# A change to a kernel

A Trainium2 kernel in raw Bass. Each change is traced through the code before it is run; then its result is given, and at the end why.

## The inputs

From the reference program:

~~~python
D_MODEL = 1024
BATCH = 1
SEQ = 256
DEPTH = 2
DEC_BATCH = 8
DEC_SEQ = 8
PAST_LEN = 2048
PAGE_SIZE = 128
N_A_LAYERS = DEPTH // 2
N_B_LAYERS = DEPTH - N_A_LAYERS
D_FF = 2816
CONV_W = 31
N_HEADS = 16
HEAD_DIM = D_MODEL // N_HEADS
N_KV = 4
GROUP = N_HEADS // N_KV
CMP_STRIDE = 16
L_CMP = 2 * CMP_STRIDE
CMP_HID = 128
SEL_BLK = 64
N_SELECT = 16
WINDOW = 512
W_BLK = 128
N_BAND = WINDOW // W_BLK + 1
SEL_QBLK = 16
N_KV_ROWS = 6
N_PAGED = 4
EPS = 1e-6
NEG = -1e30
FORCE = 1e9
F32 = jnp.float32
kernel_name = 'yoco_conformer_conv_nsa_step'
_drawn_inputs = setup_inputs
def setup_inputs(seed: int = 0) -> dict:
    key = jax.random.key(seed)
    ks = jax.random.split(key, 32)
    n_pages = PAST_LEN // PAGE_SIZE
    n_pool = (5 * DEC_BATCH * n_pages) // 4
    wbuf = min(WINDOW, PAST_LEN)
    def nrm(i, shape, scale=1.0):
        return jax.random.normal(ks[i], shape, F32) * scale
    page_table = jax.random.permutation(ks[3], n_pool)[:DEC_BATCH * n_pages]
    page_table = page_table.reshape(DEC_BATCH, n_pages).astype(jnp.int32)
    return {
        'x_prompt': nrm(0, (BATCH, SEQ, D_MODEL)),
        'x_sample': nrm(1, (DEC_BATCH, DEC_SEQ, D_MODEL)),
        'cache_kv': nrm(2, (n_pool, PAGE_SIZE, N_PAGED, N_KV, HEAD_DIM)),
        'page_table': page_table,
        'state_kv_win': nrm(4, (DEC_BATCH, wbuf, N_KV_ROWS - N_PAGED, N_KV, HEAD_DIM)),
        'state_conv': nrm(5, (N_A_LAYERS, DEC_BATCH, CONV_W - 1, D_MODEL), 0.5),
        'norm_g': 1.0 + nrm(6, (DEPTH, 3, D_MODEL), 0.02),
        'w_ff_in': nrm(7, (DEPTH, 2, D_MODEL, 2 * D_FF), D_MODEL ** -0.5),
        'w_ff_out': nrm(8, (DEPTH, 2, D_FF, D_MODEL), D_FF ** -0.5),
        'w_pw1': nrm(9, (N_A_LAYERS, D_MODEL, 2 * D_MODEL), D_MODEL ** -0.5),
        'w_dw': nrm(10, (N_A_LAYERS, CONV_W, D_MODEL), CONV_W ** -0.5),
        'b_dw': nrm(11, (N_A_LAYERS, D_MODEL), 0.01),
        'ln_g': 1.0 + nrm(12, (N_A_LAYERS, D_MODEL), 0.02),
        'ln_b': nrm(13, (N_A_LAYERS, D_MODEL), 0.01),
        'w_pw2': nrm(14, (N_A_LAYERS, D_MODEL, D_MODEL), D_MODEL ** -0.5),
        'g_kv': 1.0 + nrm(15, (D_MODEL,), 0.02),
        'w_kv': nrm(16, (D_MODEL, N_KV_ROWS * N_KV * HEAD_DIM), D_MODEL ** -0.5),
        'w_cmp1': nrm(17, (2, L_CMP, HEAD_DIM, CMP_HID), (L_CMP * HEAD_DIM) ** -0.5),
        'b_cmp1': nrm(18, (2, CMP_HID), 0.01),
        'w_cmp2': nrm(19, (2, CMP_HID, HEAD_DIM), CMP_HID ** -0.5),
        'b_cmp2': nrm(20, (2, HEAD_DIM), 0.01),
        'pe_cmp': nrm(21, (2, L_CMP, HEAD_DIM), 0.1),
        'w_qg': nrm(22, (N_B_LAYERS, D_MODEL, N_HEADS * HEAD_DIM + 3 * N_HEADS), D_MODEL ** -0.5),
        'w_o': nrm(23, (N_B_LAYERS, N_HEADS * HEAD_DIM, D_MODEL), (N_HEADS * HEAD_DIM) ** -0.5),
        'g_final': 1.0 + nrm(24, (D_MODEL,), 0.02),
    }
def setup_inputs(seed=0):
    import zlib
    import numpy as np
    out = dict(_drawn_inputs(seed))
    spreads = {}
    factors = {'b_dw': 4.247,
     'ln_g': 4.234,
     'ln_b': 8.0,
     'g_kv': 8.276,
     'b_cmp1': 59.328,
     'b_cmp2': 35.039,
     'g_final': 8.031,
     'pe_cmp': 6.192}
    for name, (base, spread) in spreads.items():
        noise = np.random.default_rng([zlib.crc32(name.encode()), seed]).standard_normal(out[name].shape)
        drawn = base * np.exp(spread * noise) if base else spread * noise
        out[name] = __import__('jax').numpy.asarray(drawn.astype(out[name].dtype))
    for name, factor in factors.items():
        out[name] = (out[name] * factor).astype(out[name].dtype)
    return out
~~~

## The kernel

This version passes the check below. Parts that the changes do not touch are left out, as marked.

~~~python
from contextlib import ExitStack
import numpy as np
import concourse.bass as bass
from concourse import mybir
from concourse.alu_op_type import AluOpType as ALU
ACT = mybir.ActivationFunctionType
F32 = mybir.dt.float32
F32R = mybir.dt.float32r
I32 = mybir.dt.int32
AX_X = mybir.AxisListType.X
P = 128
D = 1024
KT = D // P
SEQ = 256
NB = 8
NQ = 8
TS = NB * NQ
T = SEQ + TS
FF = 2816
FT = FF // P
TAPS = 31
# ... lines 22 to 30 left out
CS = 16
NCH = PAST // CS
NCP = SEQ // CS
# ... lines 34 to 48 left out
V_B1, V_B2, V_PE, V_ROWS = 88, 90, 91, 123
S_SEL, S_NEW, S_WIN, S_WNEW, S_CMP = 0, PAST, PAST + TS, PAST + TS + WIN, PAST + 2 * TS + WIN
S_COLS = S_CMP + P
CREDIT = 2
# ... lines 53 to 96 left out
class Phase:
    def __init__(self, n, dmas, cols, before):
        self.n, self.dmas, self.cols = n, dmas, cols
        self.base = before.end if before else 0
        self.loaded0 = before.loaded0 + 16 * before.dmas * before.n // 2 if before else 0
        self.end = self.base + n
    def upto(self, i, u, ahead=0):
        return i * 2 + (self.base + 2 * ahead + u + 1)
    def loaded(self, i, ahead=0):
        return i * (16 * self.dmas) + (self.loaded0 + 16 * self.dmas * (ahead + 1))
def slab_phases():
    up, down = (FT, 2, 2 * D), (2 * KT, 1, FT // 2 * P)
    wide = 2 * D
# ... lines 110 to 112 left out
    phases, last = {}, None
    for name, shape in order:
        last = phases[name] = Phase(*shape, last)
    return phases
class Seen:
    def __init__(self):
        self.n = {}
    def __getitem__(self, sem):
        return self.n.get(sem.name, 0)
    def add(self, sem, k=1):
        self.n[sem.name] = self[sem] + k
        return self[sem]
    def wait(self, eng, sem, k=1):
        eng.wait_ge(sem, self.add(sem, k))
def program(nc, ins, outs, where):
    with ExitStack() as ctx:
        def sb(name, *shape, dt=F32):
            return ctx.enter_context(nc.sbuf_tensor(name, list(shape), dt))
# ... lines 131 to 134 left out
        def sem(name):
            return ctx.enter_context(nc.semaphore(name))
        const = sb("const", P, where["sel_bias"][0])
        xT = sb("xT", P, KT, T)
        W = sb("W", P, 2, 2 * D)
        SF, SR = both("S", 8 * D)
        HF, HR = both("H", 2 * KT * T)
        GF, GR = both("G", 14968)
# ... lines 143 to 148 left out
        kT = sb("kT", P, 2, 2, T)
        w2 = sb("w2", P, 2, HD)
# ... lines 151 to 164 stand in the diff
        ptabf = sb("ptabf", P, NB)
        ptrow = sb("ptrow", 1, P, dt=I32)
# ... lines 167 to 174 left out
        PSA = ctx.enter_context(nc.psum_tensor("PSA", [P, 8, 512], F32))
        PS = [PSA[:, i, :] for i in range(8)]
# ... lines 177 to 179 left out
        ident, meanm = cn("ident"), cn("mean")
# ... lines 181 to 183 left out
        def area(a, at, *shape):
            n = int(np.prod(shape))
            names = "abcd"[:len(shape)]
            return a[:, at:at + n].rearrange(f"p ({' '.join(names)}) -> p {' '.join(names)}",
                                             **dict(zip(names, shape))) if len(shape) > 1 else a[:, at:at + n]
# ... lines 189 to 200 left out
        RAW, HI, LO = range(3)
        hR = [area(HR, p * KT * T, KT, T) for p in range(2)]
# ... lines 203 to 209 stand in the diff
        rowsf = rows[:, :, :, :].rearrange("p t c d -> p (t c d)")
        convS = rowsf[0:TS, 0:D]
        convP = rowsf[0:HIST, D:2 * D]
        hist = rowsf[0:120, 0:2 * D].rearrange("p (h d) -> p h d", h=2)
        vr = rowsf[:, 2 * D:2 * D + 3 * P]
        STG = [area(GF, 4720 + u * 4096, 8, 512) for u in range(2)]
# ... lines 216 to 222 stand in the diff
        pages = [area(GF, u * 4096, NPAGE, 256) for u in range(2)]
        kpg, vpg = pages
        STGp = [area(GF, u * 4096, 8, 512) for u in range(2)]
        qT = area(GF, 8192, KT, T)
        w1p = area(GF, 8192 + KT * T, 2, 16, P)
# ... lines 228 to 231 left out
        S = area(SF, 4096, S_COLS)
# ... lines 233 to 237 left out
        SP_ = area(SF, 4104, 4, 528)
        PTp = area(SF, 4104 + 4 * 528, 2, 5, P)
# ... lines 240 to 248 stand in the diff
            win_stored attn_in
            kt_turned kt_out0 kt_out1 s_scores s_biased c_max c_exp c_scaled imp_sum imp_sumout imp_ready
# ... lines 251 to 254 left out
        gathered = [sem("gathered0"), sem("gathered1")]
# ... lines 256 to 258 left out
        win_used = [sem("win_used0"), sem("win_used1")]
# ... lines 260 to 264 left out
        def load_pages(eng, b, c, page, used, loaded):
            eng.wait_ge(used, b + 1)
            eng.sem_inc(m["passed"], 1)
            for k in range(NPAGE):
                n = eng.value_load(ptrow[0:1, bass.ds(b * NPAGE + k, 1)], min_val=0, max_val=NPOOL - 1)
# ... lines 270 to 278 stand in the diff
            def ffn_up(layer, j):
                wi = ins["w_ff_in"][layer, j].rearrange("(k p) (h n) -> p k h n", p=P, h=2)
# ... lines 281 to 294 left out
            first, rest = slice(0, 2 * P), slice(2 * P, const.shape[1])
# ... lines 296 to 336 left out
            slabs("pw1", pw1)
            sp.wait_ge(m["lo_ready"], PH["pw1"].end + CREDIT)
# ... lines 339 to 350 stand in the diff
            wq = ins["w_qg"][0].rearrange("(k p) n -> p k n", p=P)
            def queries(i, u):
# ... lines 353 to 370 left out
            def load_keys(i, off):
                b, u = i * 2 + off, off % 2
                load_pages(sp, b, 2, kpg, K_used, K_loaded)
                sp.wait_ge(win_used[u], i + (off // 2 + 1))
                sp.sem_inc(m["passed"], 1)
                sp.dma_start(W[:, u, :], ins["state_kv_win"].rearrange("b (p r) c g d -> b p (r c g d)", r=WR)
                             [bass.ds(b, 1)].rearrange("a p c -> p (a c)")).then_inc(win_loaded[u], 16)
            load_keys(0, 0)
            with sp.Fori(0, NB // 2 - 1) as i:
# ... lines 380 to 393 stand in the diff
            pool.memset(eps[:, :], EPS).then_inc(m["pool_step"], 1)
            pool.memset(ones[:, :], 1.0).then_inc(m["pool_step"], 1)
            pool.memset(HF[:, 0:1], 0.0).then_inc(m["pool_step"], 1)
            pool.wait_ge(m["idx_ready"], 1)
            pool.wait_ge(m["evac_done"], OUTS_DOWN00 + CREDIT)
# ... lines 399 to 405 left out
                    pool.sem_inc(m["passed"], 1)
# ... lines 407 to 441 left out
        def pe_program(pe):
            seen = Seen()
# ... lines 444 to 446 left out
            def product(out, w, x, start, stop):
                pe.matmul(out, w[0], x[0], start=start, stop=False)
                pe.matmul(out, w[0], x[1], start=False, stop=False)
                return pe.matmul(out, w[1], x[0], start=False, stop=stop)
            def slabs(name, work, own_outs=True, first=None):
                ph, o = PH[name], outs_[0]
                def pair_of_slabs(i, first=None):
                    for u in range(2):
                        pe.wait_ge(m["lo_ready"], ph.upto(i, u) + CREDIT)
                        if own_outs:
                            pe.wait_ge(m["evac_done"], i * 2 + (o + u + 1))
                        work(i, u, first if u == 0 else None).then_inc(m["slab_used"], 1)
                pair_of_slabs(0, first)
                with pe.Fori(1, ph.n // 2) as i:
                    pair_of_slabs(i)
                outs_[0] += ph.n
# ... lines 463 to 478 left out
            def down(name):
                ph, o = PH[name], outs_[0]
# ... lines 481 to 497 left out
            def kv(i, u, first):
                for t, (at, n) in enumerate(TOK_TILES):
                    out = PS[2 * u][:, t * 256:t * 256 + 256] if t < 2 else PS[2 * u + 1][0:n, 0:256]
                    for k in range(KT):
                        if first and t == 0:
                            first(k)
# ... lines 504 to 512 stand in the diff
            def ffn(name, steps):
                if steps:
                    channel_mean((m["x_step"], steps))
# ... lines 516 to 545 stand in the diff
                    n = self.n
                    pe.wait_ge(m["gelu_ready"], b * 2 + 1)
# ... lines 548 to 552 left out
                    pe.wait_ge(m["gelu_ready"], b * 2 + 2)
                    for g in range(NKV):
                        out = PS[1][0:n, g * HD:g * HD + HD]
# ... lines 556 to 576 stand in the diff
            pe.wait_ge(m["consts_loaded"], 16)
            pe.wait_ge(m["x_loaded"], 32)
# ... lines 579 to 603 left out
            pe.wait_ge(m["vnew_ready"], 1)
            for k in range(KT):
                b, c = k // 4, (k % 4) * P
                pe.transpose(PS[b][0:TS, c:c + P], vnew[:, k, :], ident)
# ... lines 608 to 628 stand in the diff
            slabs("kv", kv, first=rows_in())
            pe.wait_ge(m["evac_done"], outs_[0] + CREDIT)
# ... lines 631 to 651 left out
            pe.matmul(PS[7][:, 0:3 * TS], cn("head_rows", NH), gsig[:, :], start=True, stop=True) \
# ... lines 653 to 660 stand in the diff
            for q in range(2):
                def unit(z, back, w):
                    return z * 4 + (16 * q + w + 1 - 4 * back)
                def scores(z, w):
# ... lines 665 to 671 left out
                    X, Y = PS[2 * (w % 2)], PS[2 * (w % 2) + 1]
# ... lines 673 to 727 left out
                pe.sem_inc(m["passed"], 1)
# ... lines 729 to 811 left out
            seen.wait(pe, m["h_ready"], 1)
            for g in range(6):
                t, h = g // 2, g % 2
                at, n = TOK_TILES[t]
                for k in range(4):
                    mm = pe.transpose(PS[g][0:n, k * P:k * P + P], oT[:, 4 * h + k, at:at + n], ident)
# ... lines 818 to 825 stand in the diff
                act.activation(flat_slab[u][HI][:, 0:ph.cols], flat_slab[u][RAW][:, 0:ph.cols], ACT.Copy) \
                    .then_inc(m["hi_ready"], 1)
            def slabs(name, after, work=None):
                ph = PH[name]
                with act.Fori(0, ph.n // 2 - 1) as i:
                    for u in range(2):
                        if work:
                            work(i, u)
                        split(ph, i, u, 1)
                for u in range(2):
                    if work:
                        work(ph.n // 2 - 1, u)
                    if after:
                        split(PH[after], 0, u)
# ... lines 840 to 850 left out
            def rows_hi():
                for k in range(KT):
                    seen.wait(act, m["h_raw"])
                    act.activation(hR[0][:, k, :], tmp[:, k % 4, :], ACT.Copy).then_inc(m["h_hi"], 1)
            def ffn(name, after):
                rows_hi()
# ... lines 857 to 864 stand in the diff
                        self.loaded(b, t // 8)
# ... lines 866 to 881 stand in the diff
                        act.activation(hgel[:, c, 0:4 * self.n], PS[(7, 4)[c]][:, 0:4 * self.n], ACT.Gelu_apprx_tanh,
                                       bias=cst[:, c:c + 1]).then_inc(m["gelu_ready"], 1)
                def results(self, b):
                    n = self.n
                    act.wait_ge(m["kv_ready"], b * 2 + 1)
                    act.activation(self.kout(b), PS[0][:, 0:2 * n].rearrange("p (q n) -> p q n", q=2), ACT.Identity,
                                   bias=vecs[:, V_B2:V_B2 + 1]).then_inc(m["kv_out"], 1)
                    act.wait_ge(m["kv_ready"], b * 2 + 2)
# ... lines 890 to 900 stand in the diff
                            self.relay(after, t - 14)
                        if t in (6, 14):
                            act.wait_ge(m["rl_ready"], b * 16 + (8 + 8 * (t // 14)))
                            act.sem_inc(half_used[t // 14], 1)
                        if t == 1 and last is not None:
                            self.gelus(last)
# ... lines 907 to 913 stand in the diff
            for u in range(2):
                act.sem_inc(half_used[u], CREDIT_H)
            for k in range(KT):
                act.wait_ge(m["turned"], k + 1)
                act.activation(xT[:, k, :], PS[k][:, 0:T], ACT.Copy).then_inc(m["turned_out"], 1)
# ... lines 919 to 940 left out
            act.wait_ge(m["conv_turned"], 1)
            for h in range(2):
                act.activation(convS[:, 512 * h:512 * h + 512], PS[h][0:TS, :], ACT.Copy).then_inc(m["conv_rows"], 1)
                act.activation(convP[:, 512 * h:512 * h + 512], PS[2 + h][0:HIST, :], ACT.Copy) \
                    .then_inc(m["conv_rows"], 1)
# ... lines 946 to 966 stand in the diff
            cached.relay(0, 1)
            cached.batch(0, after=1)
# ... lines 969 to 983 stand in the diff
            for k in range(KT):
                if k < KT - 1:
# ... lines 986 to 991 stand in the diff
            root()
            rows_hi()
            slabs("kv", "up10")
            for i in range(4):
                act.wait_ge(m["kT_turned"], i + 1)
                act.activation(kT[:, i // 2, i % 2, :], PS[4 + i][:, 0:T], ACT.Copy).then_inc(m["kT_out"], 1)
# ... lines 998 to 1002 left out
            act.activation(gateP[:, :, :], PS[5][:, 0:96].rearrange("p (t n) -> p t n", t=2), ACT.Sigmoid) \
# ... lines 1004 to 1013 stand in the diff
            prompt.batch(NB)
            prompt.end(NB)
# ... lines 1016 to 1076 left out
            def batch_out(b):
                act.wait_ge(m["o_ready"], b + 1)
                act.activation(osb, PS[7][:, 0:256], ACT.Copy).then_inc(m["o_copied"], 1)
            batch_scores(0, None)
            with act.Fori(0, NB - 1) as b:
                batch_scores(b + 1, b)
# ... lines 1083 to 1095 stand in the diff
            root()
        def dve_program(dve):
            seen = Seen()
            steps = [0, 0]
            def did(ins):
                steps[1] += 1
                return ins.then_inc(m["dve_step"], 1)
            def settle():
                dve.wait_ge(m["dve_step"], steps[0] + steps[1])
            def low(u, upto, cols):
                dve.wait_ge(m["hi_ready"], upto)
                raw, hi, lo = [x[:, 0:cols] for x in flat_slab[u]]
                dve.tensor_tensor(lo, raw, hi, ALU.subtract).then_inc(m["lo_ready"], 1)
            def slabs(name, after, work):
                ph = PH[name]
                def one(i, u, nxt, ahead):
                    dve.wait_ge(m["slab_used"], ph.upto(i, u) + CREDIT)
                    work(i, u)
                    if nxt:
                        low(u, nxt.upto(i if ahead else 0, u, ahead), nxt.cols)
                with dve.Fori(0, ph.n // 2 - 1) as i:
                    for u in range(2):
                        one(i, u, ph, 1)
                for u in range(2):
                    one(ph.n // 2 - 1, u, PH[after] if after else None, 0)
                outs_[0] += ph.n
# ... lines 1122 to 1124 left out
                dve.tensor_tensor(tmp[:, 2 + slot, :], x, x, ALU.mult).then_inc(m["x_step"], 1)
                dve.wait_ge(m["x_step"], step + 1)
                dve.tensor_tensor(stat[:, 0, :], stat[:, 0, :], tmp[:, 2 + slot, :], ALU.add).then_inc(m["x_step"], 1)
            def down(name, after):
                ph, o, x0 = PH[name], outs_[0], x_steps[0]
                def tile(i, u, last=False):
# ... lines 1131 to 1133 left out
                    split = not last or after
# ... lines 1135 to 1138 left out
                    dve.scalar_tensor_tensor(x, PS[2 * u][:, 0:T], 0.5, x, ALU.mult, ALU.add).then_inc(m["evac_done"], 1)
# ... lines 1140 to 1156 left out
                    dve.tensor_tensor(t, PS[2 * u + 1][:, 0:T], tmp[:, u, :], ALU.mult).then_inc(m["gate_step"], 1)
                    dve.wait_ge(m["gate_step"], i * 4 + (g0 + 2 * u + 1))
                    dve.tensor_copy(hi, t).then_inc(m["gate_step"], 1)
                    dve.wait_ge(m["gate_step"], i * 4 + (g0 + 2 * u + 2))
                    dve.tensor_tensor(lo, t, hi, ALU.subtract).then_inc(m["evac_done"], 1)
# ... lines 1162 to 1168 left out
                    dve.tensor_tensor(x, PSA[:, 2 * u:2 * u + 2, 0:T], x, ALU.add).then_inc(m["evac_done"], 1)
# ... lines 1170 to 1180 left out
            def rows_lo(k, src):
                seen.wait(dve, m["h_hi"])
                dve.tensor_tensor(hR[1][:, k, :], src, hR[0][:, k, :], ALU.subtract).then_inc(m["h_ready"], 1)
# ... lines 1184 to 1234 left out
                dve.memset(x[:, :, :, 4 * P:4 * P + 2].bitcast(F32), 0.0)
            dve.wait_ge(m["evac_done"], outs_[0] + CREDIT)
# ... lines 1237 to 1247 stand in the diff
                        lambda tap: fullS[:, k, :, bass.ds(tap, NQ)])
            for k in range(KT):
                o1, i1, o2, i2 = conv_tiles(k)
# ... lines 1251 to 1283 stand in the diff
            dve.wait_ge(m["conv_stored"], 16 * (NB + 1))
            ffn("01", V_NORM + 16, "kv")
# ... lines 1286 to 1297 left out
            def queries(i, u):
                dve.tensor_scalar(qT[:, bass.ds(i * 4 + 2 * u, 2), :], PSA[:, 2 * u:2 * u + 2, 0:T], QSCALE, None,
                                  ALU.mult).then_inc(m["evac_done"], 1)
# ... lines 1301 to 1310 stand in the diff
            settle()
            dve.tensor_reduce(gateS[:, :, :], gm, AX_X, ALU.add).then_inc(m["gate_out"], 1)
            dve.wait_ge(m["kv_out"], 2 * (NB + 1))
# ... lines 1314 to 1396 left out
            def batch_scores(b):
# ... lines 1398 to 1435 left out
                def chunk(c):
                    dve.wait_ge(m["s_scores"], b * 6 + (c + 1))
                    at = 512 * (c - 1)
                    dst, bias = (S[:, at:at + 512], selb[:, at:at + 512]) if c < 5 else \
# ... lines 1440 to 1445 left out
                dve.sem_inc(m["passed"], 1)
                did(dve.max(out=top8[:, 0, :], in_=imp[:, 0, :]))
                settle()
                dve.sem_inc(m["passed"], 1)
# ... lines 1450 to 1452 left out
                dve.sem_inc(m["passed"], 1)
                did(dve.max(out=top8[:, 1, :], in_=imp[:, 1, :]))
                settle()
                dve.sem_inc(m["passed"], 1)
# ... lines 1457 to 1481 left out
            def batch_out(b):
                dve.wait_ge(m["o_turned"], b + 1)
                ob = PS[4][:, 256:512]
                for q in range(2):
                    for g in range(2):
# ... lines 1487 to 1490 left out
                        if q:
                            s.then_inc(m["o_out"], 1)
            batch_scores(0)
# ... lines 1494 to 1507 stand in the diff
            root()
            for k in range(KT):
# ... lines 1510 to 1536 left out
def kernel(**inputs):
# ... lines 1538 to 1541 left out
    arrays, ins = {}, {}
    for name, a in {**inputs, "const": table}.items():
        a = np.ascontiguousarray(a)
        arrays[f"in_{name}"] = a
        ins[name] = nc.dram_tensor(f"in_{name}", a.shape, mybir.dt.from_np(a.dtype), kind="ExternalInput").ap()
# ... lines 1547 to 1550 left out
~~~

## The check

Each version is built for the chip and then run in the instruction-level simulator with its race detector on. The run must end, and the outputs must be finite and agree with the reference within bounds. A version can fail by a data race, a semaphore race, a deadlock, NaN or inf, wrong values, a read of memory that it has not written, or a refusal by the build. The simulator fills memory that was never written with NaN and refuses most reads of bytes that still belong to an earlier tile.

## Change 1, to the kernel above

~~~diff
--- before.py
+++ after.py
@@ -151,14 +151,12 @@
         b2v = sb("b2v", 1, 256)
         ones = sb("ones", 1, P)
         wg = sb("wg", P, KT, 48)
-        neg_ident = sb("neg_ident", P, P, dt=F32R)
-        pes = sb("pes", P, 32, 2, dt=F32R)
         wgh, wgl = sb("wgh", P, KT, 48, dt=F32R), sb("wgl", P, KT, 48, dt=F32R)
         vecs = sb("vecs", P, V_ROWS)
         wdw = sb("wdw", P, TAPS * KT)
         cst, cst_part = sb("cst", P, 2), sb("cst_part", P, 2)
         eps = sb("eps", P, 1)
-        warm = sb("warm", P, 1)
+        warm = sb("warm", P, 32)
         stat = sb("stat", P, 3, T)
         tmp = sb("tmp", P, 4, T)
         ptab = sb("ptab", P, NB, dt=I32)
@@ -203,7 +201,6 @@
         gR = [area(GR, p * FT * T, FT, T) for p in range(2)]
         oT = area(HF, KT * T, KT, T)
         csum = oT
-        sq = area(HF, 0, KT, T)
         xin = area(GF, 0, 3, D)
         full = area(GF, 0, KT, FULL_W)
         fullS = full[:, :, PROMPT_W:].rearrange("p k (b r) -> p k b r", b=NB)
@@ -216,7 +213,7 @@
         w1 = W[:, :, :].rearrange("p c (j h) -> p c j h", h=P)
         w1s = [area(SR, part * 4096, 2, 16, P) for part in range(2)]
         RTs = area(HR, 0, 2, 2, 514), area(GR, 12912, 2, 2, 514)
-        RTp = area(HR, 0, 2, 2, 66), area(HR, KT * T, 2, 2, 66)
+        RTp = area(HF, 0, 2, 2, 66)
         hgel = area(W[:, 1, :], 0, 2, 512)
         RL = area(W[:, 1, :], 1024, 2, 512)
         vnew = stat[:, :, :].rearrange("p a t -> p (a t)")[:, 0:KT * TS].rearrange("p (k t) -> p k t", k=KT)
@@ -240,9 +237,9 @@
         qsl = area(SF, 4104 + 4 * 528 + 1280, 2, 256)
         yout = area(SF, 0, 3, D)
         PH = slab_phases()
-        names = """hi_ready lo_ready x_step gate_step h_raw h_hi w1_loaded w1p_loaded w1_high w1_low rt_high rt_low wg_hi cst_ready passed kv_stored conv_stored consts_loaded vecs_loaded x_loaded misc_loaded hist_loaded slab_used evac_done act_glu
+        names = """hi_ready lo_ready x_step gate_step h_raw h_hi w1_loaded w1p_loaded w1_high w1_low rt_high wg_hi cst_ready passed kv_stored conv_stored consts_loaded vecs_loaded x_loaded misc_loaded hist_loaded slab_used evac_done act_glu
             turned turned_out sq_ready ssum_ready mean_ready std_ready rstd_ready h_ready setup_done
-            conv_step conv_init hist_out cen_ready idx_ready slot_ready rt_turned rt_ready rl_ready vnew_ready z_ready gelu_ready
+            conv_step ln_step hist_out cen_ready idx_ready slot_ready rt_turned rt_ready rl_ready vnew_ready z_ready gelu_ready
             kv_ready kv_out conv_turned conv_rows stored kT_turned kT_out prow_loaded q_ready
             gate_logits gate_sig gate_spread gate_out gate_mul dve_step
             qsl_ready p_scores p_biased p_max p_exp p_scaled p_turned p_PT p_out o_evac oP_turned oP_out
@@ -270,9 +267,14 @@
                 src = cache[bass.ds(n, 1), :, c, :, :].rearrange("a t g d -> t (a g d)")
                 eng.dma_start(page[:, k, :], src).then_inc(loaded, 16)
         def sp_program(sp):
-            def slabs(name, load):
+            def slabs(name, load, first=None):
                 ph = PH[name]
-                with sp.Fori(0, ph.n // 2) as i:
+                if first:
+                    for u in range(2):
+                        for sem_, n in first[u]:
+                            sp.wait_ge(sem_, n)
+                        load(0, u)
+                with sp.Fori(1 if first else 0, ph.n // 2) as i:
                     for u in range(2):
                         sp.wait_ge(m["lo_ready"], ph.upto(i, u))
                         load(i, u)
@@ -339,12 +341,12 @@
             for c in range(2):
                 sp.dma_start(w1[:, c, :, :], ins["w_cmp1"][c].rearrange("(j s) d h -> (s d) j h", s=2)) \
                   .then_inc(m["w1_loaded"], 16)
-            sp.wait_ge(m["kv_out"], 2 * NB)
             def wide(src):
                 def load(i, u):
                     sp.dma_start(W256[u][RAW], src[:, :, bass.ds(i * 512 + u * 256, 256)]).then_inc(slab_loaded[u], 16)
                 return load
-            slabs("pw2", wide(ins["w_pw2"][0].rearrange("(k p) n -> p k n", p=P)))
+            slabs("pw2", wide(ins["w_pw2"][0].rearrange("(k p) n -> p k n", p=P)),
+                  first=[[(m["w1_low"], 2), (m["cst_ready"], 2)], [(m["kv_out"], 2 * NB)]])
             ffn(0, 1)
             slabs("kv", wide(ins["w_kv"].rearrange("(k p) n -> p k n", p=P)))
             ffn(1, 0)
@@ -380,14 +382,13 @@
                 for u in range(2):
                     load_keys(i, u + 1)
             load_keys(NB // 2 - 1, 1)
-            sp.wait_ge(m["o_out"], 2 * NB)
             wo = ins["w_o"][0].rearrange("(q g z d) n -> q g d z n", q=2, g=2, z=NZ)
             def out_proj(i, u):
                 for q in range(2):
                     for g in range(2):
                         sp.dma_start(W256[u][RAW][g * HD:g * HD + HD, q * NZ:q * NZ + NZ, :],
                                      wo[q, g, :, :, bass.ds(i * 512 + u * 256, 256)]).then_inc(slab_loaded[u], 16)
-            slabs("o", out_proj)
+            slabs("o", out_proj, first=[[(win_used[u], 1 + NB // 2)] for u in range(2)])
             ffn(1, 1)
         CREDIT_H = 1
         def pool_program(pool):
@@ -504,9 +505,9 @@
                         mm = product(out, [x[:, k, at:at + n] for x in hR], [W256[u][p][:, k, :] for p in (HI, LO)],
                                      k == 0, k == KT - 1)
                 return mm
-            def channel_mean(ready):
+            def channel_mean(ready, bank=4):
                 seen.wait(pe, *ready)
-                pe.matmul(PS[4][:, 0:T], meanm, stat[:, 0, :], start=True, stop=True).then_inc(m["mean_ready"], 1)
+                pe.matmul(PS[bank][:, 0:T], meanm, stat[:, 0, :], start=True, stop=True).then_inc(m["mean_ready"], 1)
             def rows_in():
                 n = seen.add(m["h_ready"], KT) - KT
                 return lambda k: pe.wait_ge(m["h_ready"], n + k + 1)
@@ -516,30 +517,27 @@
                 slabs("up" + name, gated, first=rows_in())
                 down("down" + name)
             class Compression:
-                def __init__(self, n, RT):
-                    self.n, self.RT = n, RT
+                def __init__(self, n, layer):
+                    self.n, self.layer = n, layer
                 def turn(self, b, t):
                     n, c = self.n, t % 2
                     pe.wait_ge(m["rt_ready"], b * 16 + (t + 1))
                     pe.wait_ge(m["rl_ready"], b * 16 + (t + 1))
                     for g in range(NKV):
-                        tr = pe.matmul(PS[5 + c][:, g * n:g * n + n], RL[0:n, c, g * P:g * P + P], ident[0:n, 0:n],
-                                       start=g == 0, stop=g == 3, is_transpose=True)
+                        tr = pe.transpose(PS[5 + c][:, g * n:g * n + n], RL[0:n, c, g * P:g * P + P], ident[0:n, 0:n])
                     tr.then_inc(m["rt_turned"], 1)
-                def low_part(self, b, t):
-                    n, j, c = self.n, t // 2, t % 2
-                    pe.wait_ge(m["rt_high"], b * 16 + (t + 1))
-                    pe.matmul(PS[5 + c][:, 0:4 * n], neg_ident[:, :], self.RT[0][:, j % 2, c, 0:4 * n], start=False,
-                              stop=True, skip_group_check=True).then_inc(m["rt_low"], 1)
                 def first_layer(self, b, t):
                     n, j, c = self.n, t // 2, t % 2
                     pe.wait_ge(m["rt_ready"], b * 16 + (t + 1 + CREDIT))
-                    if t < 2 and not (isinstance(b, int) and b == 0):
-                        pe.wait_ge(m["gelu_ready"], b * 2 + (c - 1))
+                    if t < 2:
+                        if isinstance(b, int) and b == 0:
+                            pe.wait_ge(m["w1_low"], 2)
+                        else:
+                            pe.wait_ge(m["gelu_ready"], b * 2 + (c - 1))
                     z = PS[(7, 4)[c]][:, 0:4 * n]
                     for h in range(2):
-                        mm = product(z, [w[:, c, 8 * h + j, :] for w in w1s],
-                                     [x[:, j % 2, c, h:4 * n + h] for x in self.RT], t < 2 and h == 0, j == 7 and h == 1)
+                        mm = self.layer(z, c, 8 * h + j, lambda x: x[:, j % 2, c, h:4 * n + h], t < 2 and h == 0,
+                                        j == 7 and h == 1)
                     if t >= 14:
                         mm.then_inc(m["z_ready"], 1)
                 def second_layer(self, b):
@@ -556,21 +554,18 @@
                         pe.matmul(out, ones[0:1, 0:n], b2v[0:1, g * HD:g * HD + HD], start=True, stop=False)
                         mm = pe.matmul(out, hgel[:, 1, g * n:g * n + n], w2[:, 1, :], start=False, stop=True)
                     mm.then_inc(m["kv_ready"], 1)
-                def batch(self, b, last=None):
+                def batch(self, b, last=None, at12=None):
                     for t in range(16):
                         self.turn(b, t)
-                        if t:
-                            self.low_part(b, t - 1)
-                        elif last is not None:
-                            self.low_part(last, 15)
                         if t > 1:
                             self.first_layer(b, t - 2)
                         elif last is not None:
                             self.first_layer(last, 14 + t)
                         if t == 4 and last is not None:
                             self.second_layer(last)
+                        if t == 12 and at12:
+                            at12()
                 def end(self, b):
-                    self.low_part(b, 15)
                     self.first_layer(b, 14)
                     self.first_layer(b, 15)
                     self.second_layer(b)
@@ -608,21 +603,22 @@
                 mm = pe.transpose(PS[2 + b][0:HIST, c:c + P], full[:, k, PROMPT_W - HIST:PROMPT_W], ident)
             mm.then_inc(m["conv_turned"], 1)
             pe.wait_ge(m["conv_rows"], 4)
-            pe.wait_ge(m["w1_low"], 1)
-            pe.wait_ge(m["misc_loaded"], 16 * 7)
+            pe.wait_ge(m["w1_loaded"], 32)
             for c in range(2):
                 for j in range(16):
-                    for part in range(2):
-                        mm = pe.matmul(PS[3][:, 2 * c:2 * c + 2], w1s[part][:, c, j, :], pes[:, 16 * c + j, :],
-                                       start=j == 0 and part == 0, stop=j == 15 and part == 1)
+                    mm = pe.matmul(PS[3][:, c:c + 1], w1[:, c, j, :], vecs[:, V_PE + 16 * c + j:V_PE + 16 * c + j + 1],
+                                   start=j == 0, stop=j == 15)
             mm.then_inc(m["turned"], 1)
-            cached = Compression(P, RTs)
+            pe.wait_ge(m["cst_ready"], 2)
+            pe.wait_ge(m["misc_loaded"], 16 * 7)
+            cached = Compression(P, lambda z, c, j, rows_, start, stop: product(
+                z, [w[:, c, j, :] for w in w1s], [rows_(x) for x in RTs], start, stop))
             cached.batch(0)
-            with pe.Fori(0, NB - 1) as b:
+            with pe.Fori(0, NB - 2) as b:
                 cached.batch(b + 1, b)
+            cached.batch(NB - 1, NB - 2, lambda: channel_mean((m["ssum_ready"], 1), 3))
             cached.end(NB - 1)
-            channel_mean((m["ssum_ready"], 1))
-            channel_mean((m["ssum_ready"], 1))
+            channel_mean((m["ln_step"], KT))
             slabs("pw2", pair, first=rows_in())
             ffn("01", SQ)
             channel_mean((m["x_step"], SQ))
@@ -653,8 +649,9 @@
                 .then_inc(m["gate_spread"], 1)
             pe.wait_ge(m["evac_done"], outs_[0] + CREDIT)
             pe.wait_ge(m["gate_out"], 1)
-            pe.wait_ge(m["w1_low"], 2)
-            prompt = Compression(NCP, RTp)
+            pe.wait_ge(m["w1p_loaded"], 32)
+            prompt = Compression(NCP, lambda z, c, j, rows_, start, stop: pe.matmul(
+                z, w1p[:, c, j, :], rows_(RTp), start=start, stop=stop))
             prompt.batch(NB)
             prompt.end(NB)
             pe.wait_ge(m["kv_out"], 2 * (NB + 1))
@@ -818,8 +815,10 @@
                 mm.then_inc(m["y_turned"], 1)
         def act_program(act):
             seen = Seen()
+            warmed = [0]
             def warm_up(func):
-                act.activation(warm[:, :], eps[:, :], func)
+                act.activation(warm[:, warmed[0]:warmed[0] + 1], eps[:, :], func)
+                warmed[0] += 1
             def split(ph, i, u, ahead=0):
                 act.wait_ge(slab_loaded[u], ph.loaded(i, ahead))
                 act.wait_ge(m["slab_used"], ph.upto(i, u, ahead))
@@ -857,8 +856,9 @@
                 glu("up" + name, "down" + name, 0, ACT.Silu)
                 slabs("down" + name, after)
             class Compression:
-                def __init__(self, n, RT, halves, loaded, kout, vout):
-                    self.n, self.RT, self.halves, self.loaded, self.kout, self.vout = n, RT, halves, loaded, kout, vout
+                def __init__(self, n, RT, out_sem, halves, loaded, kout, vout):
+                    self.n, self.RT, self.out_sem, self.halves, self.loaded = n, RT, out_sem, halves, loaded
+                    self.kout, self.vout = kout, vout
                 def relay(self, b, t):
                     n, j, c = self.n, t // 2, t % 2
                     if t % 8 == 0:
@@ -866,16 +866,11 @@
                     src = self.halves[j // 4][0:n, 2 * (j % 4):2 * (j % 4) + 2, c * 256:c * 256 + 256]
                     act.activation(RL[0:n, c, :].rearrange("p (g s d) -> p s g d", g=NKV, s=2),
                                    src.rearrange("p s (g d) -> p s g d", g=NKV), ACT.Copy).then_inc(m["rl_ready"], 1)
-                def high_part(self, b, t):
+                def turned_out(self, b, t):
                     n, j, c = self.n, t // 2, t % 2
                     act.wait_ge(m["rt_turned"], b * 16 + (t + 1))
-                    act.activation(self.RT[0][:, j % 2, c, 0:4 * n], PS[5 + c][:, 0:4 * n], ACT.Copy) \
-                        .then_inc(m["rt_high"], 1)
-                def low_part(self, b, t):
-                    n, j, c = self.n, t // 2, t % 2
-                    act.wait_ge(m["rt_low"], b * 16 + (t + 1))
-                    act.activation(self.RT[1][:, j % 2, c, 0:4 * n], PS[5 + c][:, 0:4 * n], ACT.Copy) \
-                        .then_inc(m["rt_ready"], 1)
+                    act.activation(self.RT[:, j % 2, c, 0:4 * n], PS[5 + c][:, 0:4 * n], ACT.Copy) \
+                        .then_inc(self.out_sem, 1)
                 def gelus(self, b):
                     for c in range(2):
                         act.wait_ge(m["z_ready"], b * 2 + (c + 1))
@@ -890,11 +885,7 @@
                     act.activation(self.vout(b), PS[1][0:n, 0:256], ACT.Copy).then_inc(m["kv_out"], 1)
                 def batch(self, b, last=None, after=None):
                     for t in range(16):
-                        self.high_part(b, t)
-                        if t:
-                            self.low_part(b, t - 1)
-                        elif last is not None:
-                            self.low_part(last, 15)
+                        self.turned_out(b, t)
                         if t < 14:
                             self.relay(b, t + 2)
                         elif after is not None:
@@ -907,7 +898,6 @@
                         if t == 6 and last is not None:
                             self.results(last)
                 def end(self, b):
-                    self.low_part(b, 15)
                     self.gelus(b)
                     self.results(b)
             act.sem_inc(m["rt_ready"], CREDIT)
@@ -946,21 +936,16 @@
             act.wait_ge(m["misc_loaded"], 16 * 7)
             act.activation(wgh[:, :, :], wg[:, :, :], ACT.Copy).then_inc(m["wg_hi"], 1)
             act.wait_ge(m["w1_loaded"], 32)
-            for c in range(2):
+            for c in (1, 0):
                 act.activation(w1s[0][:, c, :, :], w1[:, c, :, :], ACT.Copy).then_inc(m["w1_high"], 1)
-            act.activation(pes[:, :, 0], vecs[:, V_PE:V_PE + 32], ACT.Copy)
-            act.activation(neg_ident[:, :], ident, ACT.Copy, scale=-1.0).then_inc(m["w1_high"], 1)
             act.wait_ge(m["turned"], KT + 8)
             for c in range(2):
-                act.activation(cst_part[:, c:c + 1], PS[3][:, 2 * c:2 * c + 1], ACT.Identity,
+                act.activation(cst[:, c:c + 1], PS[3][:, c:c + 1], ACT.Identity,
                                bias=vecs[:, V_B1 + c:V_B1 + c + 1]).then_inc(m["cst_ready"], 1)
-                act.wait_ge(m["cst_ready"], 2 * c + 1)
-                act.activation(cst[:, c:c + 1], PS[3][:, 2 * c + 1:2 * c + 2], ACT.Identity,
-                               bias=cst_part[:, c:c + 1]) \
-                    .then_inc(m["cst_ready"], 1)
-            act.wait_ge(m["cst_ready"], 4)
+            act.wait_ge(m["cst_ready"], 2)
+            act.wait_ge(m["w1_low"], 1)
             warm_up(ACT.Gelu_apprx_tanh)
-            cached = Compression(P, RTs, STG, lambda b, u: act.wait_ge(gathered[u], b * 128 + 128),
+            cached = Compression(P, RTs[0], m["rt_high"], STG, lambda b, u: act.wait_ge(gathered[u], b * 128 + 128),
                                  lambda b: kcT[:, bass.ds(b, 1), :, :].rearrange("p a q n -> p (a q) n"),
                                  lambda b: vc[:, bass.ds(b, 1), :].rearrange("p a n -> p (a n)"))
             cached.relay(0, 0)
@@ -969,15 +954,19 @@
             with act.Fori(0, NB - 2) as b:
                 cached.batch(b + 1, b, b + 2)
             cached.batch(NB - 1, NB - 2)
-            cached.end(NB - 1)
             seen.wait(act, m["mean_ready"])
-            seen.wait(act, m["cen_ready"])
-            act.activation(sq[:, :, :], csum[:, :, :], ACT.Square).then_inc(m["sq_ready"], 1)
-            for u in range(2):
-                split(PH["pw2"], 0, u)
+            cached.gelus(NB - 1)
+            split(PH["pw2"], 0, 0)
+            cached.results(NB - 1)
+            for k in range(KT):
+                seen.wait(act, m["cen_ready"])
+                if k >= 4:
+                    act.wait_ge(m["ln_step"], k - 3)
+                act.activation(tmp[:, k % 4, :], csum[:, k, :], ACT.Square).then_inc(m["sq_ready"], 1)
             root()
-            seen.wait(act, m["cen_ready"])
+            warm_up(ACT.Silu)
             def silu(k):
+                seen.wait(act, m["cen_ready"])
                 act.activation(csum[:, k, :], csum[:, k, :], ACT.Silu, scale=vecs[:, V_LNG + k:V_LNG + k + 1],
                                bias=vecs[:, V_LNB + k:V_LNB + k + 1]).then_inc(m["h_raw"], 1)
             silu(0)
@@ -986,6 +975,7 @@
                     silu(k + 1)
                 seen.wait(act, m["h_raw"])
                 act.activation(hR[0][:, k, :], csum[:, k, :], ACT.Copy).then_inc(m["h_hi"], 1)
+            split(PH["pw2"], 0, 1)
             slabs("pw2", "up01")
             root()
             ffn("01", "kv")
@@ -1004,10 +994,8 @@
                 .then_inc(m["gate_sig"], 1)
             act.wait_ge(m["gate_logits"], 2)
             act.activation(gsig[:, :], PS[6][0:NH, 0:3 * TS], ACT.Sigmoid).then_inc(m["gate_sig"], 1)
-            act.wait_ge(m["w1p_loaded"], 32)
-            act.activation(w1s[0][:, :, :, :], w1p[:, :, :, :], ACT.Copy).then_inc(m["w1_high"], 1)
             warm_up(ACT.Gelu_apprx_tanh)
-            prompt = Compression(NCP, RTp, STGp, lambda b, u: act.wait_ge(m["prow_loaded"], 32),
+            prompt = Compression(NCP, RTp, m["rt_ready"], STGp, lambda b, u: act.wait_ge(m["prow_loaded"], 32),
                                  lambda b: kcTp[:, :, :], lambda b: vcp[:, :])
             prompt.relay(NB, 0)
             prompt.relay(NB, 1)
@@ -1083,13 +1071,14 @@
                 batch_out(b)
             for g in range(6):
                 probs_out(NB - 1, g)
+            act.wait_ge(m["pt_out"], 6 * NB + CREDIT)
+            split(PH["o"], 0, 0)
             batch_out(NB - 1)
             act.wait_ge(m["o_out"], 2 * NB)
             act.wait_ge(m["oP_out"], 4)
             for k in range(KT):
                 act.activation(hR[0][:, k, :], oT[:, k, :], ACT.Copy).then_inc(m["h_hi"], 1)
-            for u in range(2):
-                split(PH["o"], 0, u)
+            split(PH["o"], 0, 1)
             slabs("o", "up11")
             root()
             ffn("11", None)
@@ -1237,11 +1226,6 @@
             dve.wait_ge(m["hist_out"], 4)
             dve.tensor_copy(vnew.rearrange("p k (b r) -> p k b r", b=NB), fullS[:, :, :, HIST:]) \
                 .then_inc(m["vnew_ready"], 1)
-            for c in range(2):
-                dve.wait_ge(m["w1_high"], c + 1)
-                dve.tensor_tensor(w1s[1][:, c, :, :], w1[:, c, :, :], w1s[0][:, c, :, :], ALU.subtract)
-            dve.wait_ge(m["w1_high"], 3)
-            dve.tensor_tensor(pes[:, :, 1], vecs[:, V_PE:V_PE + 32], pes[:, :, 0], ALU.subtract).then_inc(m["w1_low"], 1)
             def conv_tiles(k):
                 return (csum[:, k, 0:SEQ], lambda tap: full[:, k, bass.ds(tap, SEQ)],
                         csum[:, k, SEQ:].rearrange("p (b r) -> p b r", b=NB),
@@ -1251,33 +1235,65 @@
                 for o, x in ((o1, i1(0)), (o2, i2(0))):
                     dve.tensor_scalar(o, x, wdw[:, k:k + 1], vecs[:, V_BDW + k:V_BDW + k + 1], ALU.mult, ALU.add) \
                         .then_inc(m["conv_step"], 1)
-            with dve.Fori(0, TAPS - 1) as j:
-                for k in range(KT):
+            for i, c in enumerate((1, 0)):
+                dve.wait_ge(m["w1_high"], i + 1)
+                dve.tensor_tensor(w1s[1][:, c, :, :], w1[:, c, :, :], w1s[0][:, c, :, :], ALU.subtract) \
+                    .then_inc(m["w1_low"], 1)
+            TAPS_AT_ONCE = 4
+            def compression_step(b, t):
+                j, c = t // 2, t % 2
+                dve.wait_ge(m["rt_high"], b * 16 + (t + 1))
+                dve.tensor_tensor(RTs[1][:, j % 2, c, 0:4 * P], PS[5 + c][:, 0:4 * P], RTs[0][:, j % 2, c, 0:4 * P],
+                                  ALU.subtract).then_inc(m["rt_ready"], 1)
+            def convolution_step(b, t):
+                a = t // 4
+                for k in range(2 * (t % 4), 2 * (t % 4) + 2):
                     o1, i1, o2, i2 = conv_tiles(k)
                     for h, (o, x) in enumerate(((o1, i1), (o2, i2))):
-                        dve.wait_ge(m["conv_step"], j * 16 + (2 * k + h + 1))
-                        dve.scalar_tensor_tensor(o, x(j + 1), wdw[:, bass.ds(j * KT + (KT + k), 1)], o,
+                        dve.wait_ge(m["conv_step"], b * (16 * TAPS_AT_ONCE) + (16 * a + 2 * k + h + 1))
+                        dve.scalar_tensor_tensor(o, x(b * TAPS_AT_ONCE + (a + 1)),
+                                                 wdw[:, bass.ds(b * (TAPS_AT_ONCE * KT) + (a * KT + KT + k), 1)], o,
                                                  ALU.mult, ALU.add).then_inc(m["conv_step"], 1)
-            dve.wait_ge(m["conv_step"], 16 * TAPS)
-            dve.wait_ge(m["conv_turned"], 1)
-            dve.tensor_reduce(stat[:, 0, :], csum[:, :, :].rearrange("p k t -> p t k"), AX_X, ALU.add) \
-                .then_inc(m["ssum_ready"], 1)
+            with dve.Fori(0, NB - 1) as b:
+                for t in range(16):
+                    compression_step(b, t)
+                    convolution_step(b, t)
+            left = (TAPS - 1 - (NB - 1) * TAPS_AT_ONCE) * 4
+            for t in range(16):
+                compression_step(NB - 1, t)
+                if t < left:
+                    convolution_step(NB - 1, t)
+                if t == left:
+                    dve.wait_ge(m["conv_step"], 16 * TAPS)
+                    dve.wait_ge(m["conv_turned"], 1)
+                    dve.tensor_reduce(stat[:, 0, :], csum[:, :, :].rearrange("p k t -> p t k"), AX_X, ALU.add) \
+                        .then_inc(m["ssum_ready"], 1)
             seen.wait(dve, m["mean_ready"])
-            mu = PSA[:, 4:5, 0:T].broadcast_to([P, KT, T])
-            dve.tensor_tensor(csum[:, :, :], csum[:, :, :], mu, ALU.subtract).then_inc(m["cen_ready"], 1)
-            seen.wait(dve, m["sq_ready"])
-            dve.tensor_reduce(stat[:, 0, :], sq[:, :, :].rearrange("p k t -> p t k"), AX_X, ALU.add) \
-                .then_inc(m["ssum_ready"], 1)
-            for u in range(2):
-                low(u, PH["pw2"].base + u + 1, PH["pw2"].cols)
+            did(dve.memset(stat[:, 0, :], 0.0))
+            settle()
+            for k in range(KT + 1):
+                if k < KT:
+                    dve.tensor_tensor(csum[:, k, :], csum[:, k, :], PS[3][:, 0:T], ALU.subtract) \
+                        .then_inc(m["cen_ready"], 1)
+                if k:
+                    seen.wait(dve, m["sq_ready"])
+                    if k > 1:
+                        dve.wait_ge(m["ln_step"], k - 1)
+                    dve.tensor_tensor(stat[:, 0, :], stat[:, 0, :], tmp[:, (k - 1) % 4, :], ALU.add) \
+                        .then_inc(m["ln_step"], 1)
+            low(0, PH["pw2"].base + 1, PH["pw2"].cols)
             root()
-            dve.tensor_tensor(csum[:, :, :], csum[:, :, :], stat[:, 2:3, :].broadcast_to([P, KT, T]), ALU.mult) \
-                .then_inc(m["cen_ready"], 1)
+            for k in range(KT):
+                dve.tensor_tensor(csum[:, k, :], csum[:, k, :], stat[:, 2, :], ALU.mult).then_inc(m["cen_ready"], 1)
+                if k == 0:
+                    did(dve.memset(stat[:, 0, :], 0.0))
+                if k > 1:
+                    rows_lo(k - 2, csum[:, k - 2, :])
+            rows_lo(KT - 2, csum[:, KT - 2, :])
+            rows_lo(KT - 1, csum[:, KT - 1, :])
+            low(1, PH["pw2"].base + 2, PH["pw2"].cols)
             dve.wait_ge(m["wg_hi"], 1)
-            dve.tensor_tensor(wgl[:, :, :], wg[:, :, :], wgh[:, :, :], ALU.subtract)
-            did(dve.memset(stat[:, 0, :], 0.0))
-            for k in range(KT):
-                rows_lo(k, csum[:, k, :])
+            did(dve.tensor_tensor(wgl[:, :, :], wg[:, :, :], wgh[:, :, :], ALU.subtract))
             settle()
             residual_pair("pw2", "up01")
             root()
@@ -1301,10 +1317,7 @@
             slabs("q", None, queries)
             dve.wait_ge(m["evac_done"], outs_[0] + CREDIT)
             dve.wait_ge(m["gate_spread"], 1)
-            for x in RTp:
-                dve.memset(x[:, :, :, 4 * NCP:4 * NCP + 2].bitcast(F32), 0.0)
-            dve.wait_ge(m["w1_high"], 4)
-            dve.tensor_tensor(w1s[1][:, :, :, :], w1p[:, :, :, :], w1s[0][:, :, :, :], ALU.subtract).then_inc(m["w1_low"], 1)
+            dve.memset(RTp[:, :, :, 4 * NCP:4 * NCP + 2], 0.0)
             gm = tmp[:, 1, 0:3 * TS].rearrange("p (n q) -> p n q", q=NQ)
             own = cn("own_query").rearrange("p (a q) -> p a q", a=1).broadcast_to([P, 3 * NB, NQ])
             did(dve.tensor_tensor(gm, PS[7][:, 0:3 * TS].rearrange("p (n q) -> p n q", q=NQ), own, ALU.mult))
@@ -1494,14 +1507,14 @@
             with dve.Fori(0, NB - 1) as b:
                 batch_scores(b + 1)
                 batch_out(b)
+            low(0, PH["o"].base + 1, PH["o"].cols)
             batch_out(NB - 1)
             steps[0], steps[1] = 0, sbase + NB * SSTEPS
             for k in range(KT):
                 rows_lo(k, oT[:, k, :])
             did(dve.memset(stat[:, 0, :], 0.0))
             settle()
-            for u in range(2):
-                low(u, PH["o"].base + u + 1, PH["o"].cols)
+            low(1, PH["o"].base + 2, PH["o"].cols)
             residual_pair("o", "up11")
             root()
             ffn("11", V_NORM + 40, None)
~~~

### Trace

1. The hunks in order.
 - Buffers: `neg_ident`, `pes` and `sq` go, `warm` gets 32 columns, and `RTp` becomes one F32 area of HF.
 - Semaphores: `rt_low` and `conv_init` go, `ln_step` comes.
 - SP: `slabs(first=)` for pw2 and o replaces the blanket waits on `kv_out` and `o_out`.
 - PE: `channel_mean` takes a bank; `low_part` goes; transposes become plain; the prompt layer is one F32 matmul; cst reads raw `w1` and `vecs`; the mean moves into batch 7 at t=12, bank 3.
 - ACT: `turned_out` replaces high and low parts; cst takes 2 steps; squares go row by row into `tmp`; the u=0 splits of pw2 and o move earlier.
 - DVE: compression low part interleaved with convolution; row-wise LayerNorm; `RTp` memset; an earlier `low(0, …)` call for o.

2. Space: `neg_ident` (512 bytes) and `pes` (256) leave a partition, `warm` adds 124. The total shrinks.

3. SP pw2. Does load(0,0) overwrite live `w1`? `w1` c=0 is W[:,0,:]. Its readers are PE (cst), ACT (`w1_high`) and DVE (`w1_low`). `[(m["w1_low"], 2), (m["cst_ready"], 2)]` covers all three, since cst follows `turned`. `hgel` and `RL` lie in W[:,1], and load(0,1) waits for `kv_out` 16. The dropped `lo_ready` wait is covered by the earlier `sp.wait_ge(m["lo_ready"], PH["pw1"].end + CREDIT)`. The loop from 1 waits base+u+3, which with credit 2 means that slab base+u was lowered.

4. SP o. For slot u the window loads wait for `win_used` 1, 2, 3, 4, so 1+NB//2 = 5 means all four were consumed. W[:,u,:] is then free of window data.

5. cst on PE. `w1` and `vecs` are F32, the output is one column of PS[3]. `start` for c=1 clears the bank's bits but not the data, and the c=0 group is finished by then. PE waits `w1_loaded` 32. `vecs` has no wait here; its load is in lines left out, but norm gains sit in the same tensor and feed rows that PE waited for long before. The PS[3] readers of convP finished at `conv_rows` 4.

6. ACT order before compression. `RL` covers W[:,1,1024:2048], which is `w1` c=1. DVE lowers c in (1, 0) order, so `act.wait_ge(m["w1_low"], 1)` means c=1 is read. PE's reading ended at `turned` KT+8. PE's first layer for b=0 waits `w1_low` 2. These close.

7. Compression ring, b=0. `rt_ready` starts at 2.
 - turn(0,0) waits 1 and turn(0,1) waits 2: both pass at once. turn(0,2) waits 3, which needs DVE step 0, so bank 5 has been read by ACT (before `rt_high`) and DVE.
 - first_layer(0,0) waits 3: step 0 done, both RTs written.
 - Slot reuse: step 4 rewrites RTs slot (0,0). ACT's write follows `rt_turned` 5, from turn(0,4), which PE issues after first_layer(0,1) and hence after first_layer(0,0). The Trainium skill's TensorE page says matmuls start and complete in program order. DVE's write follows `rt_high`.
 - Batch 7: turn(7,15) waits 128, and first_layer(7,15) waits 130 = 2+128, exactly the final count.
 - `rt_ready` has ACT and DVE as incrementers. ACT's initial credit precedes any `rt_high`, and its prompt increments follow PE's turn(8,0), issued after the wait for 130. The order is fixed.

8. Operands of the DVE subtract: one PSUM input, `RTs[0]` in SBUF, output in SBUF. The Trainium skill's PSUM page allows a single PSUM tensor input. The four transposes write disjoint columns in one bank and nothing accumulates there, so their start flags do no harm. Columns 512 and 513 are zeroed by the unchanged memset.

9. Convolution counts. The initial taps give 16. Step (b,t) has a = t//4, and waits b·64+16a+2k+h+1: for b=0, t=0, k=0, h=0 that is 1; for b=6, t=15, k=7, h=1 it is 384+48+16=448. Before that step the count is 16+27·16+15=463, so it is met. Last batch: left=(30-28)·4=8, so a reaches 1 and the tap is 28+1+1=30. The `wdw` column is 7·32+8+8+k=240+k, below 248. The final count is 16·31=496, as waited.

10. Does the mean at t=12 deadlock? DVE gives `ssum_ready` after compression step 8 of batch 7, needing PE turn 8 and ACT only. PE waits for it after first_layer(7,10). DVE then serves steps 9 to 15 and waits for `mean_ready` afterwards. ACT waits `mean_ready` after its batch, then gelus. No cycle. Bank 3 is idle: the layers use 7 and 4, the second layer 0 and 1, transposes 5 and 6.

11. Early pw2 split. `flat_slab[0][HI]` may lie on `w1s` in SR. `cached.gelus(NB - 1)` waits `z_ready` 16, so PE has finished with `w1s`. Load(0,0) does not depend on `kv_out`, so ACT reaches `results`, which releases load(0,1). `low(0, …)` comes after all squares; base+1 then base+2 agree with ACT's split order.

12. LayerNorm rows. For k=4 ACT waits `ln_step` 1: add 0 has read tmp slot 0. For k=7 it waits 4. DVE add index k-1 waits `ln_step` k-1, and the first follows the settled memset. PE's second mean waits 8, and bank 4 was read by gelus before the squares. Could DVE at mult and `rows_lo(k-2)` block ACT? The copy of k-2 needs silu(k-1), which needs mult(k-1), already issued. `csum` and `hR[1]` are the same bytes, but `h_hi` follows ACT's copy of row k, so the in-place subtract is ordered. The memset of stat 0 follows `root()`, after PE's mean.

13. Prompt. `RTp` and `w1p` are both F32, so the matmul is uniform. Who orders the memset of columns 64:66 before PE's h=1 read? DVE's queue is strict FIFO, a later DVE instruction increments `gate_out`, after a settle, and PE waits `gate_out` 1. HF's old rows were read by then (`evac_done`, `gate_spread`). PE's `w1p_loaded` 32 replaces ACT's wait. turn(8,0) waits 129, satisfied; first_layer(8,0) waits `gelu_ready` 15 and (8,1) waits 16, satisfied.

14. Early o split. ACT waits `pt_out` 6·NB+CREDIT, then writes HI[0] before batch_out(7). Whether that area holds probabilities still read by PE, and whether `pt_out` carries a credit, lies in lines left out. The wait chain itself has no cycle: the split needs only `win_used` and `slab_used`, and DVE's `low(0, …)` needs only that split.

15. `warm` columns: `warmed` rises once per traced call, and the printed calls are few against 32. Each removed semaphore's printed waits went with it.

16. Weighing: no printed line fails. The riskiest new access is the early write of `flat_slab[0][HI]` for pw2 over `w1s`, closed by the `z_ready` wait in `gelus`. The one for o is closed only as far as its `pt_out` wait is printed, and leaves some doubt. The forecast is a pass.

Verdict before the run: it passes the check (chance of passing: 80 in 100).

### Result

The version passed the check.

## Why change 1 passed

A near version failed with a data race:

~~~text
RaceCondition: Single-core race (core 0)
WRITE(W) without proper synchronization with prior op READ(W) which is DVE instruction #236, but this WRITE is only synchronized with DVE instructions through #218.
Prior Instruction I-3867 : DVE TensorTensor wait:S[w1_high]>=2 out=[dt.float32r@S_f32r_set+6144:[[8192, 128], [1, 2048]]] in=[dt.float32@W_set+2048:[[4096, 128], [1, 2048]], dt.float32r@S_f32r_set+2048:[[8192, 128], [1, 2048]]] op=AluOpType.subtract  update:S[w1_low]++1
[cut]
~~~

From that version to this one:

~~~diff
--- before.py
+++ after.py
@@ -157,5 +157,5 @@
         cst, cst_part = sb("cst", P, 2), sb("cst_part", P, 2)
         eps = sb("eps", P, 1)
-        warm = sb("warm", P, 1)
+        warm = sb("warm", P, 32)
         stat = sb("stat", P, 3, T)
         tmp = sb("tmp", P, 4, T)
@@ -532,5 +532,5 @@
                     if t < 2:
                         if isinstance(b, int) and b == 0:
-                            pe.wait_ge(m["w1_low"], c + 1)
+                            pe.wait_ge(m["w1_low"], 2)
                         else:
                             pe.wait_ge(m["gelu_ready"], b * 2 + (c - 1))
@@ -816,6 +816,8 @@
         def act_program(act):
             seen = Seen()
+            warmed = [0]
             def warm_up(func):
-                act.activation(warm[:, :], eps[:, :], func)
+                act.activation(warm[:, warmed[0]:warmed[0] + 1], eps[:, :], func)
+                warmed[0] += 1
             def split(ph, i, u, ahead=0):
                 act.wait_ge(slab_loaded[u], ph.loaded(i, ahead))
@@ -935,5 +937,5 @@
             act.activation(wgh[:, :, :], wg[:, :, :], ACT.Copy).then_inc(m["wg_hi"], 1)
             act.wait_ge(m["w1_loaded"], 32)
-            for c in range(2):
+            for c in (1, 0):
                 act.activation(w1s[0][:, c, :, :], w1[:, c, :, :], ACT.Copy).then_inc(m["w1_high"], 1)
             act.wait_ge(m["turned"], KT + 8)
@@ -942,4 +944,5 @@
                                bias=vecs[:, V_B1 + c:V_B1 + c + 1]).then_inc(m["cst_ready"], 1)
             act.wait_ge(m["cst_ready"], 2)
+            act.wait_ge(m["w1_low"], 1)
             warm_up(ACT.Gelu_apprx_tanh)
             cached = Compression(P, RTs[0], m["rt_high"], STG, lambda b, u: act.wait_ge(gathered[u], b * 128 + 128),
@@ -1233,6 +1236,6 @@
                     dve.tensor_scalar(o, x, wdw[:, k:k + 1], vecs[:, V_BDW + k:V_BDW + k + 1], ALU.mult, ALU.add) \
                         .then_inc(m["conv_step"], 1)
-            for c in range(2):
-                dve.wait_ge(m["w1_high"], c + 1)
+            for i, c in enumerate((1, 0)):
+                dve.wait_ge(m["w1_high"], i + 1)
                 dve.tensor_tensor(w1s[1][:, c, :, :], w1[:, c, :, :], w1s[0][:, c, :, :], ALU.subtract) \
                     .then_inc(m["w1_low"], 1)
~~~

The place that could most easily have broken is the first relay. `RL = area(W[:, 1, :], 1024, 2, 512)` lies on the c=1 half of `w1`, which DVE still reads to form `w1s[1]`. In the kernel before change 1, PE waited for `w1_low` before the cst products and ACT waited for those products, so every relay came after DVE's subtracts. The change forms cst from raw `w1`, which takes DVE out of that chain.

`act.wait_ge(m["w1_low"], 1)` puts it back. It suffices because ACT and DVE both go through c in `(1, 0)`, so the first increment marks the c=1 read. PE needs both halves and waits for 2.

The near version lacked the ACT wait and lowered c=1 second. Its message names that subtract: `wait:S[w1_high]>=2`, reading `W_set+2048`, which is W[:,1,:]. The unordered WRITE(W) is synchronized with DVE only through #218, before #236. The writing instruction is cut off; it is likely ACT's relay into `RL`. The deciding rule comes from code and message: a write over a buffer must be ordered after its last reader, here by a wait on the semaphore that this reader raises. A wait of 1 with the old c order is not run; it would have marked only the c=0 read.

On a chip. No chip run of this version is shown, and a pass in the simulator leaves that open.

The trace in hindsight. The forecast was right. Step 6 decided it: it found `RL` on `w1` c=1 and closed it with the c order, "`act.wait_ge(m["w1_low"], 1)` means c=1 is read", which is exactly what the near version lacked. Step 16 ranked the pw2 split over `w1s` as riskiest, though the near version broke at the place of step 6. Step 14 rested on left-out lines about the area under `flat_slab[0][HI]` and the credit of `pt_out`; step 5 relied on an unprinted order for the `vecs` load. The pass settles both for the simulator's check only.

To carry over. When a change takes an engine out of a dependency chain, list the buffers which that engine still reads and find a new wait for each later overwrite. When one count of a semaphore stands for one half of a buffer, check that producer and consumer go through the halves in the order that the waiter assumes.
